# A change to a kernel

A Trainium2 kernel in raw Bass. Each change is traced through the code before it is run; then its result is given, and at the end why.

## The inputs

From the reference program:

~~~python
D_MODEL = 2048
BATCH = 1
SEQ = 256
DEPTH = 2
N_META = 16
GRID_W = 64
EPS = 1e-6
NA_HEADS = 8
NA_DIM = 128
NA_WIDTH = NA_HEADS * NA_DIM
WIN_H = 8
WIN_W = 16
NA_QB = 16
NA_KSPAN = NA_QB + WIN_W
ML_HEADS = 4
ML_QK = 128
ML_V = 256
ML_QK_WIDTH = ML_HEADS * ML_QK
ML_WIDTH = ML_HEADS * ML_V
ML_CHUNK = 64
MIX_WIDTH = NA_WIDTH + ML_WIDTH
EVEN_SIZES = (NA_WIDTH, NA_WIDTH, NA_WIDTH, ML_QK_WIDTH, ML_QK_WIDTH, ML_WIDTH, ML_WIDTH, 4 * ML_HEADS)
EVEN_IN = 3 * NA_WIDTH + 2 * ML_QK_WIDTH + 2 * ML_WIDTH + 4 * ML_HEADS
GLA_HEADS = 4
GLA_DK = 256
GLA_DV = 512
GLA_KW = GLA_HEADS * GLA_DK
GLA_VW = GLA_HEADS * GLA_DV
GLA_RANK = 16
GLA_TAU = 16.0
GLA_CHUNK = 64
ODD_SIZES = (GLA_KW, GLA_KW, GLA_VW, GLA_VW, GLA_RANK, GLA_RANK)
ODD_IN = 2 * GLA_KW + 2 * GLA_VW + 2 * GLA_RANK
D_FF = 5632
CONV_W = 3
N_EVEN = (DEPTH + 1) // 2
N_ODD = DEPTH // 2
kernel_name = 'hybrid_natten_mlstm_gla_encoder'
_drawn_inputs = setup_inputs
def setup_inputs(seed: int = 0) -> dict:
    key = jax.random.key(seed)
    ks = jax.random.split(key, 24)
    nrm = lambda kk, shape, scale: jax.random.normal(kk, shape, jnp.float32) * scale
    gain = lambda kk, shape: 1.0 + nrm(kk, shape, 0.02)
    f_bias = jnp.linspace(3.0, 6.0, ML_HEADS, dtype=jnp.float32)
    zeros_h = jnp.zeros((ML_HEADS,), jnp.float32)
    gate_offset = jnp.concatenate([zeros_h, f_bias, zeros_h, f_bias])
    return {
        'x': nrm(ks[0], (BATCH, SEQ, D_MODEL), 1.0),
        'meta_tokens': nrm(ks[1], (N_META, D_MODEL), 1.0),
        'norm_mix': gain(ks[2], (DEPTH, D_MODEL)),
        'norm_ffn': gain(ks[3], (DEPTH, D_MODEL)),
        'ab_w_in': nrm(ks[4], (N_EVEN, D_MODEL, EVEN_IN), D_MODEL ** -0.5),
        'ab_gate_bias': nrm(ks[5], (N_EVEN, 4 * ML_HEADS), 0.01) + gate_offset,
        'ab_q_gain': gain(ks[6], (N_EVEN, NA_DIM)),
        'ab_k_gain': gain(ks[7], (N_EVEN, NA_DIM)),
        'ab_rel_bias': nrm(ks[8], (N_EVEN, NA_HEADS, 2 * WIN_H - 1, 2 * WIN_W - 1), 0.02),
        'ab_ml_gain': gain(ks[9], (N_EVEN, ML_WIDTH)),
        'ab_w_out': nrm(ks[10], (N_EVEN, MIX_WIDTH, D_MODEL), MIX_WIDTH ** -0.5),
        'c_w_in': nrm(ks[11], (N_ODD, D_MODEL, ODD_IN), D_MODEL ** -0.5),
        'c_gate_up': nrm(ks[12], (N_ODD, 2, GLA_RANK, GLA_KW), GLA_RANK ** -0.5),
        'c_gate_bias': nrm(ks[13], (N_ODD, 2, GLA_KW), 0.1),
        'c_head_gain': gain(ks[14], (N_ODD, GLA_VW)),
        'c_w_out': nrm(ks[15], (N_ODD, GLA_VW, D_MODEL), GLA_VW ** -0.5),
        'ffn_w_up': nrm(ks[16], (DEPTH, D_MODEL, 2 * D_FF), D_MODEL ** -0.5),
        'ffn_conv_w': nrm(ks[17], (DEPTH, CONV_W, 2 * D_FF), CONV_W ** -0.5),
        'ffn_conv_b': nrm(ks[18], (DEPTH, 2 * D_FF), 0.01),
        'ffn_w_down': nrm(ks[19], (DEPTH, D_FF, D_MODEL), D_FF ** -0.5),
    }
def setup_inputs(seed=0):
    import zlib
    import numpy as np
    out = dict(_drawn_inputs(seed))
    spreads = {}
    factors = {'ab_q_gain': 8.0,
     'ab_k_gain': 8.0,
     'ab_rel_bias': 49.058,
     'ab_ml_gain': 5.2,
     'c_gate_bias': 2.868,
     'c_head_gain': 19.691,
     'ffn_conv_b': 5.145,
     'norm_ffn': 4.345}
    for name, (base, spread) in spreads.items():
        noise = np.random.default_rng([zlib.crc32(name.encode()), seed]).standard_normal(out[name].shape)
        drawn = base * np.exp(spread * noise) if base else spread * noise
        out[name] = __import__('jax').numpy.asarray(drawn.astype(out[name].dtype))
    for name, factor in factors.items():
        out[name] = (out[name] * factor).astype(out[name].dtype)
    return out
~~~

## The kernel

This version passes the check below. Parts that the changes do not touch are left out, as marked.

~~~python
import numpy as np
import concourse.bass as bass
from concourse import mybir
from contextlib import ExitStack
F32 = mybir.dt.float32
F32R = mybir.dt.float32r
BF16 = mybir.dt.bfloat16
U16 = mybir.dt.uint16
ALU = mybir.AluOpType
ACT = mybir.ActivationFunctionType
AX = mybir.AxisListType
P = 128
D = 2048
KT = D // P
SEQ, META = 256, 16
T = SEQ + META
Q0 = META - 2
# ... lines 18 to 20 left out
NA_HEADS, ML_HEADS, GLA_HEADS = 8, 4, 4
# ... lines 22 to 55 left out
def build(nc, x, meta_tokens, norm_mix, norm_ffn, ab_w_in, ab_gate_bias, ab_q_gain, ab_k_gain,
# ... lines 57 to 84 left out
    add("gl_out0", c_w_out[0], half, 2, "resid", ready=64, t0=Q0)
    add("gl_out1", c_w_out[0], half, 2, "resid", row0=8, x0=8, ready=72, t0=Q0)
    ffn(1, 80, Q0, META)
# ... lines 88 to 93 left out
    for g, before in zip(gemms[1:], gemms):
# ... lines 95 to 99 left out
    with ctx:
        place = {"at": 16512}
        def sb(name, shape, dt=F32, at=None):
            size = int(np.prod(shape[1:])) * (2 if dt in (BF16, U16) else 4)
            if at is None:
                at = place["at"]
                place["at"] = (at + size + 31) // 32 * 32
            assert at + size <= 229344, (name, at, size)
            return nc.alloc_sbuf_tensor_at(name, shape, dt, offset=at)
        h = sb("h", [P, KT, T])
        act_hi = sb("act_hi", [P, KT, 2, T // 2], F32R)
        act_lo = sb("act_lo", [P, KT, 2, T // 2], F32R)
        raw = sb("raw", [P, 4, 4 * 256])
# ... lines 113 to 119 stand in the diff
        lmask_at = place["at"] - KT * (GATES + LRS) * 4
        lmask = sb("lmask", [P, 7, P], BF16, at=lmask_at)
        tail_at = place["at"]
        tail = sb("tail", [P, T])
# ... lines 124 to 127 left out
        zone = place["at"]
        TB = T * 4
        GE = 48 * T + 3 * D
        proj_all = sb("proj_all", [P, GE + 8 * T], at=zone)
        proj = proj_all[:, 0:48 * T].rearrange("p (k t) -> p k t", t=T)
        v_tok = sb("v_tok", [P, 3, D], at=zone + 48 * TB)
        M = zone + 48 * TB + 3 * D * 4
        row_c = sb("row_c", [P, 2, T], at=M)
        row_f = sb("row_f", [ML_HEADS, 2, T], at=M + 2 * TB)
        row_l = sb("row_l", [ML_HEADS, 2, T], at=M + 4 * TB)
        row_b = sb("row_b", [ML_HEADS, 2, T], at=M + 6 * TB)
        row_m = sb("row_m", [ML_HEADS, 2, T], at=M + 8 * TB)
        ml_x = sb("ml_x", [P, 2, T], at=M + 2 * TB)
        ml_p = sb("ml_p", [P, 2, T], at=M + 4 * TB)
        ml_ptt = sb("ml_ptt", [P, 2, T], at=M + 6 * TB)
        ml_ptr = sb("ml_ptr", [P, T], F32R, at=M + 8 * TB)
        ml_raw = sb("ml_raw", [META, T], at=M + 17 * TB)
        vm_ml = sb("vm_ml", [META, 2, P], at=zone + 4 * TB)
        ml_sum = sb("ml_sum", [P, T], at=M + 9 * TB)
# ... lines 147 to 152 stand in the diff
        row_r = sb("row_r", [P, 2, T], F32R, at=zone + 2 * TB)
        strip = sb("strip", [P, 2, SW], at=M + 10 * TB)
        selrow = sb("selrow", [P, ML_HEADS, P], at=M + 10 * TB + 2 * SW * 4)
        cols = sb("cols", [P, 3, 2, 2, ML_HEADS], at=M + 10 * TB + 2 * SW * 4 + 2048)
        den = sb("den", [P, 8], at=M + 10 * TB + 2 * SW * 4 + 2048 + 192)
        y_ml = sb("y_ml", [P, 8, T], at=zone + 32 * TB)
        q_rev = sb("q_rev", [P, NA_HEADS, 2 * P], at=zone + 24 * TB)
        sq2 = sb("sq2", [P, 2, 2, T], at=M + 2 * TB)
        rt2 = sb("rt2", [P, 2, T], at=M + 10 * TB)
        na_s = sb("na_s", [P, 2, T], at=M + 6 * TB)
        na_p = sb("na_p", [P, 2, T], at=M + 8 * TB)
        pt = sb("pt", [P, 2, 2, T], at=zone + 40 * TB)
        bias = sb("bias", [P, 4, T], at=zone + 44 * TB)
        pt_r = sb("pt_r", [P, 2, T], F32R, at=M + 14 * TB)
        pt_raw = sb("pt_raw", [META, 2, T], at=M + 10 * TB)
        vm_na = sb("vm_na", [META, 2, P], at=M + 12 * TB)
        na_m = sb("na_m", [META, NA_HEADS, META], at=M + 16 * TB)
        na_mt = sb("na_mt", [META, NA_HEADS, META], at=M + 16 * TB + NA_HEADS * META * 4)
# ... lines 171 to 176 stand in the diff
        ge = sb("ge", [P, 2, 2, T], at=zone + 40 * TB)
        gl_e = proj_all[:, GE:GE + 8 * T].rearrange("p (s k j t) -> p s k j t", s=2, k=2, j=2)
        at_t = sb("at_t", [P, 2, 2, T], at=M + 8 * TB)
        at_m = sb("at_m", [P, 2, T], at=M + 12 * TB)
        at_r = sb("at_r", [P, T], F32R, at=M + 18 * TB)
        v_r = sb("v_r", [P, D], F32R, at=zone + 48 * TB)
# ... lines 183 to 189 left out
        kc = sb("kc", [P, 2, 2, T], at=M + 14 * TB)
        MT = max(PARTS)
        g_both = sb("g_both", [P, MT, 2, 2, T // 2], F32R, at=zone)
        g_hi, g_lo = g_both[:, :, 0, :, :], g_both[:, :, 1, :, :]
        acc = sb("acc", [P, 2, 2, T], at=zone + 2 * MT * TB)
        sg = sb("sg", [P, 2, T], at=zone + (2 * MT + 4) * TB)
        gp = sb("gp", [P, 2, T], at=zone + (2 * MT + 6) * TB)
        un = sb("un", [P, 2, 2, T], at=zone + (2 * MT + 8) * TB)
        sq = sb("sq", [P, KT, T], at=zone + 48 * TB)
        tok = sb("tok", [P, 2, D], at=zone)
        tok_m = sb("tok_m", [P, 2, P], at=zone + 16 * TB)
        meta_g = sb("meta_g", [P, KT, META], at=zone + 24 * TB)
        ssq = sb("ssq", [P, 3], at=zone + 25 * TB)
        squared = sb("squared", [P, 2, D], at=zone + 30 * TB)
        squared_m = sb("squared_m", [P, 2 * P], at=zone + 26 * TB)
        stage = sb("stage", [P, 9, P], at=M)
        ostage = sb("ostage", [P, 2, D], at=zone + 48 * TB)
        ostage_b = sb("ostage_b", [P, 256], at=zone + 48 * TB + 2 * D * 4)
        ps = ctx.enter_context(nc.psum_tensor("ps", [P, 8, 512], F32))
        pm = [ps[:, 4 + b, :] for b in range(4)]
        names = {}
        def S(name):
            if name not in names:
                names[name] = ctx.enter_context(nc.semaphore(name))
            return names[name]
        landed = [S(f"weights_landed{j}") for j in range(4)]
        all_sems = """const_done ones_done half_in hi_half split_half meta_done meta_hi meta_ready ssq_ready ssq_spread gain_in param_in conv_in tail_in c_tail_in meta_in gup_in hi_done split_done used bank_free u_ready conv_mid gates_done
            silu_done mid_done mid_split act_chain dve_chain pool_chain xT_done h_dve h_act par_done par_evac
            sq_ready sq_added ss_ready rt_ready rs_ready x_hi act_ready n_ready tail_high tail_split tail_done tail_evac
            vt_done vt_copied qk_sq qk_ss qk_rt qk_ready rq_rt bias_ready
            na_scores na_biased na_max na_exp na_norm na_ptdone na_ptcopied na_pv na_stored mask_done tail_added
# ... lines 221 to 227 stand in the diff
            S(n)
        def bcast(ap, n, at=1):
            dims = [list(v) for v in ap.ap]
            dims.insert(at, [0, n])
            return bass.AP(ap.tensor, ap.offset, dims)
        def parted(ap):
            dims = [list(v) for v in ap.ap]
            step, n = dims.pop()
            return bass.AP(ap.tensor, ap.offset, dims + [[step, 2], [2 * step, n // 2]])
        def strided(ap, dims):
            return bass.AP(ap.tensor, ap.offset, [list(ap.ap[0])] + dims)
# ... lines 239 to 254 left out
        def total_of(ap, l, right):
# ... lines 256 to 262 left out
            return bass.AP(v.tensor, v.offset, dims)
# ... lines 264 to 270 left out
        def woven(hd, j, t0, n, H):
# ... lines 272 to 274 left out
            return bass.AP(proj_all, x0, dims if H == 1 else dims + [[1, H]])
# ... lines 276 to 278 left out
            return proj[:, (2 * hd + e) if e < 2 else (8 + 2 * hd + e - 2), :]
        E_ML, E_NA = list(range(32, 40)), list(range(16, 24))
        GL_TICKS = 80
        GL_VT = {4 * (k + 1): (2 * k, 2 * k + 1) for k in range(8)}
# ... lines 283 to 290 stand in the diff
        def before(t, table):
            return sum((len(v) if isinstance(v, tuple) else 1) for q, v in table.items() if q < t)
        NORM_V = [V_MIX, V_FFN, V_MIX + KT, V_FFN + KT]
        NORM_READY = [0, 32, 48, 80]
# ... lines 295 to 308 left out
        MIX0, UNIT, PER_HEAD = 15, 3, 9
        WEIGH0 = MIX0 + 11
# ... lines 311 to 317 left out
        WEIGH_AT = {t + 4: n // 2 for t, n in NA_AT.items() if n % 2}
# ... lines 319 to 321 left out
        def at_tick(t, start, every, count):
            n = (t - start) // every
            return n if (t - start) % every == 0 and 0 <= n < count else None
# ... lines 325 to 336 left out
        def _(sp):
# ... lines 338 to 358 left out
            for p in range(KT // 2):
                c0, n = 2 * p * P, 2 * P
                sp.dma_start(tok[:, :, c0:c0 + n],
                             bass.AP(x.tensor, x.offset + c0, [[D, P], [P * D, 2], [1, n]])).then_inc(S(f"tok_in{p}"), 16)
# ... lines 363 to 367 left out
            for v, n in ((norm_ffn, 32), (ab_ml_gain, 8), (c_head_gain, 16), (ab_q_gain, 1), (ab_k_gain, 1), (c_gate_bias, 16)):
                sp.dma_start(stage[at:at + n, 8, :], bass.AP(v.tensor, v.offset, [[P, n], [1, P]])).then_inc(S("param_in"), 16)
# ... lines 370 to 386 left out
        def _(pool):
            chain = Chain(pool, S("pool_chain"))
            g_ = nc.gpsimd
# ... lines 390 to 394 left out
            g_.memset(v_r[:, 1024:2048].bitcast(F32), 0.0).then_inc(S("pads"), 1)
# ... lines 396 to 402 left out
            g_.memset(row_c[:, :, :], 0.0).then_inc(S("pads"), 1)
            chain.link(g_.memset(selrow[:, :, :], 0.0))
            chain.link(g_.affine_select(out=selrow[:, :, :], in_=selrow[:, :, :], compare_op=ALU.not_equal, fill=1.0, base=0,
                                        pattern=[[-1, ML_HEADS], [0, P]], channel_multiplier=1))
            g_.affine_select(out=selrow[:, :, :], in_=selrow[:, :, :], compare_op=ALU.not_equal, fill=1.0, base=-ROW_LO,
                             pattern=[[-1, ML_HEADS], [0, P]], channel_multiplier=1).then_inc(S("sel_done"), 1)
            pool.wait_ge(S("ml_cols"), 1)
            g_.memset(ml_ptr[:, :].bitcast(F32), 0.0).then_inc(S("pads"), 1)
            pool.wait_ge(S("pads"), 3)
            def v_low(n, v):
                pool.wait_ge(S("vt_copied"), n + 1)
                c = VT_COL[n]
                g_.tensor_tensor(v_r[32:32 + META, c:c + P], v[:, n % 2, :], v_r[0:META, c:c + P].bitcast(F32),
                                 ALU.subtract).then_inc(S("v_low"), 1)
                pool.wait_ge(S("v_low"), n + 1)
            for t in range(QK_FIRST):
                for n, _ in EVEN_VT.get(t - 1, ()):
                    v_low(n, vm_ml)
                hd = at_tick(t, WEIGH0 - 1, PER_HEAD, ML_HEADS)
                if hd is not None:
                    pool.wait_ge(S("ml_ptcopied"), 3 * hd + 3)
                    g_.tensor_tensor(ml_ptr[64:64 + META, :], ml_raw[:, :], ml_ptr[0:META, :].bitcast(F32),
                                     ALU.subtract).then_inc(S("ml_ptlow"), 1)
                    pool.wait_ge(S("ml_ptlow"), hd + 1)
                hd = at_tick(t, WEIGH0 + 1, PER_HEAD, ML_HEADS)
                if hd is not None:
# ... lines 429 to 434 stand in the diff
            chain.link(g_.memset(winmask[:, :], 0.0))
            for half_ in range(2):
                w = winmask[64 * half_:64 * half_ + 64, 0:GRID_W - WIN_W]
                chain.link(g_.affine_select(out=w, in_=w, compare_op=ALU.is_ge, fill=NEG,
# ... lines 439 to 441 left out
                chain.link(g_.affine_select(out=w, in_=w, compare_op=ALU.is_gt, fill=NEG,
                                            base=(GRID_W - 1) + WIN_W // 2 - WIN_W, pattern=[[-1, GRID_W - WIN_W]],
                                            channel_multiplier=-1))
            for b in range(4):
                chain.link(g_.memset(bias[:, b, 0:META], 0.0))
            def biased(n):
                pool.wait_ge(S(f"bias_in{n % 4}"), 32 * (n // 4 + 1))
                b = bias[:, n % 4, META:T].rearrange("p (r c) -> p r c", r=ROWS)
                g_.tensor_tensor(b, b, bcast(winmask[:, :], ROWS), ALU.add).then_inc(S("bias_ready"), 1)
# ... lines 451 to 453 left out
            for t in range(META0, EVEN_TICKS):
# ... lines 455 to 458 left out
                if t in WEIGH_AT:
# ... lines 460 to 463 left out
                    g_.tensor_tensor(pt_r[64:64 + META, hd % 2, :], pt_raw[:, hd % 2, :], pt_r[0:META, hd % 2, :].bitcast(F32),
                                     ALU.subtract).then_inc(S("na_ptlow"), 1)
                    pool.wait_ge(S("na_ptlow"), hd + 1)
            pool.wait_ge(S("ss_ready"), 3)
            g_.memset(at_m[:, :, :], 0.0)
            g_.memset(at_r[:, :].bitcast(F32), 0.0)
            g_.memset(v_r[:, :].bitcast(F32), 0.0).then_inc(S("pads"), 1)
            pool.wait_ge(S("tail_done"), 2)
            for l in range(7):
                H = LEVELS[l][1]
                m = lmask[:, l, :]
                for d in range(2):
                    hf = m.rearrange("p (g b) -> p g b", b=2 * H)[:, :, (0 if d else H):(H if d else 2 * H)]
                    lo = H if d else 0
                    chain.link(g_.memset(hf, 1.0))
                    chain.link(g_.affine_select(out=hf, in_=hf, compare_op=ALU.is_ge, fill=0.0, base=-lo,
                                                pattern=[[-2 * H, P // (2 * H)], [0, H]], channel_multiplier=1))
                    g_.affine_select(out=hf, in_=hf, compare_op=ALU.is_ge, fill=0.0, base=lo + H - 1,
                                     pattern=[[2 * H, P // (2 * H)], [0, H]],
                                     channel_multiplier=-1).then_inc(S("lmask_done"), 1)
            chain.link(g_.memset(qv_mask[:, 0:2], 1.0))
            g_.affine_select(out=qv_mask[:, 0:2], in_=qv_mask[:, 0:2], compare_op=ALU.is_ge, fill=0.0, base=META - 3,
                             pattern=[[0, 2]], channel_multiplier=-1)
            g_.tensor_scalar(qv_mask[:, 2:4], ident[0:META, META - 2:META], 2.0, None, ALU.mult)
            g_.tensor_copy(qv_mask[:, 4:5], ident[0:META, META - 1:META])
            g_.tensor_copy(qv_mask[:, 5:6], ident[0:META, META - 2:META - 1]).then_inc(S("qv_mask_done"), 1)
            for t in range(GL_TICKS):
                for n in GL_VT.get(t - 1, ()):
                    v_low(16 + n, vm)
                if t in AT_SPLIT:
                    hd = AT_SPLIT[t]
                    pool.wait_ge(S("gl_ah"), hd + 1)
# ... lines 496 to 501 stand in the diff
                pool.wait_ge(S("po_sq"), 4 + hd + 1)
                a, b = bc[:, 0, 2 * hd:2 * hd + 2, Q0:T], bc[:, 1, 2 * hd:2 * hd + 2, Q0:T]
                chain.link(g_.tensor_tensor(a, a, b, ALU.add))
                g_.tensor_tensor(a[:, 0, :], a[:, 0, :], a[:, 1, :], ALU.add).then_inc(S("po_sum"), 1)
        @block.scalar
        def _(act):
            chain = Chain(act, S("act_chain"))
            A = nc.scalar.activation
            act.dma_start(stage[0:32, 8, :], bass.AP(norm_mix.tensor, norm_mix.offset, [[P, 32], [1, P]])).then_inc(S("gain_in"), 16)
            act.dma_start(tok_m[:, :, :], bass.AP(meta_tokens.tensor, meta_tokens.offset, [[2 * P, P], [1, 2 * P]])).then_inc(S("meta_in"), 16)
            def load_tail(w, c0, n, o, arrived):
                act.dma_start(tail_w[:, :, o:o + n], bass.AP(w.tensor, w.offset + c0,
# ... lines 514 to 657 left out
            def vt_copy(n, b):
# ... lines 659 to 667 left out
                A(v_tok[:, 1:3, c:c + P], strided(pm[b], [[P, 2], [1, P]]), ACT.Copy).then_inc(S("vt_copied"), 1)
            def load_bias(n):
# ... lines 670 to 672 left out
                for rr in range(2):
# ... lines 674 to 676 left out
                    act.dma_start(dst, bass.AP(ab_rel_bias.tensor, off, [[1, GRID_W], [31, ROWS], [1, GRID_W]])).then_inc(S(f"bias_in{n % 4}"), 16)
            def even():
                M_ = ML_HEADS
                for t in range(EVEN_TICKS):
# ... lines 681 to 708 left out
                    hd = at_tick(t, CB0 + 1, 1, M_)
                    if hd is not None:
# ... lines 711 to 714 left out
                    u = at_tick(t, MIX0 + 4, UNIT, 3 * M_)
                    if u is not None:
                        t0, tn = TILES[u % 3]
                        act.wait_ge(S("ml_ptdone"), u + 1)
                        if u % 3 == 0 and u:
                            act.wait_ge(S("ml_pv"), u // 3)
# ... lines 721 to 727 left out
                        A(ml_ptt[:, :, t0:t0 + tn], strided(pm[3], [[P, 2], [1, tn]]), ACT.Copy).then_inc(S("ml_ptcopied"), 1)
                    hd = at_tick(t, WEIGH0 + 1, PER_HEAD, M_)
                    if hd is not None:
                        act.wait_ge(S("ml_pv"), hd + 1)
                        A(y_ml[:, 2 * hd:2 * hd + 2, :], ps[:, 4:6, 0:T], ACT.Copy).then_inc(S("ml_stored"), 1)
                        act.wait_ge(S("ml_stored"), hd + 1)
# ... lines 734 to 740 stand in the diff
                            act.wait_ge(S("ml_normed"), hd)
                        A(e_rr[:, :], pm[0][:, 0:T], ACT.Sqrt, bias=eps[:, 0:1], scale=1.0 / 256).then_inc(S("po_rt"), 1)
                    if t in SIGMOID:
# ... lines 744 to 746 left out
                        A(o_, o_, ACT.Sigmoid).then_inc(S("po_gate"), 1)
                    u = at_tick(t, MIX0 + 1, UNIT, 3 * M_)
                    if u is not None:
# ... lines 750 to 758 left out
                    if t in QK_AT:
                        k = QK_AT[t]
                        if k == 0:
                            act.wait_ge(S("ml_used"), 3 * M_)
# ... lines 763 to 777 left out
                    if n is not None:
                        if n == 0:
                            act.wait_ge(S("ml_made"), 8)
# ... lines 781 to 824 left out
                    for k in Y_SPLIT.get(t, ()):
                        act.wait_ge(S("used"), 8 * (G["ml_out"]["it0"] - 1) + 5 + k // 4)
                        act.wait_ge(S("ml_made"), k + 1)
# ... lines 828 to 904 left out
            def gla():
                act.wait_ge(S("bank_free"), 2 + G["v_in"]["gr0"])
                for t in range(GL_TICKS):
                    for n in GL_VT.get(t - 1, ()):
                        vt_copy(16 + n, 2 + n % 2)
                    if t - 1 in WEIGH:
                        n = WEIGH[t - 1]
                        act.wait_ge(S("gl_pv"), n + 1)
                        A(o_tile(n)[:, Q0:T], pm[2 + n % 2][:, Q0:T], ACT.Copy).then_inc(S("gl_stored"), 1)
                    if t in AT_SPLIT:
# ... lines 915 to 920 left out
                        A(at_r[0:META, Q0:T], at_m[0:META, hd % 2, Q0:T], ACT.Copy)
                        A(at_r[32:32 + META, Q0:T], at_m[0:META, hd % 2, Q0:T], ACT.Copy).then_inc(S("gl_ah"), 1)
                    if t in SILU:
                        hd = SILU[t]
                        act.wait_ge(S("bank_free"), 2 + G["v_in"]["gr0"] + 8 + 2 * (hd + 1))
                        g4 = proj[:, 32 + 4 * hd:36 + 4 * hd, Q0:T]
                        A(g4, g4, ACT.Silu).then_inc(S("po_gate"), 1)
                    if t in SQUARE:
                        hd = SQUARE[t]
                        act.wait_ge(S("gl_stored"), 4 * hd + 4)
                        for j in range(2):
# ... lines 932 to 937 stand in the diff
                        A(bc[:, 0, 2 * hd, Q0:T], pm[2 + hd % 2][:, Q0:T], ACT.Sqrt, bias=eps[:, 1:2],
                          scale=1.0 / (512 * GLA_SCALE ** 2)).then_inc(S("po_rt"), 1)
                    if t in HEAD_AT:
                        hd = HEAD_AT.index(t)
# ... lines 942 to 956 left out
            def high(k):
                act.wait_ge(S("n_ready"), k + 1)
                act.wait_ge(S("used"), 8 * (G["gl_out0"]["it0"] - 1) + 5 + k // 4)
                A(act_hi[:, k, :, Q0 // 2:], parted(o_tile(k)[:, Q0:T]), ACT.Copy).then_inc(S("x_hi"), 1)
# ... lines 961 to 992 left out
        def _(dve):
# ... lines 994 to 996 left out
            V.memset(ones[:, :], 1.0).then_inc(S("ones_done"), 1)
# ... lines 998 to 1003 left out
            def lo(g, it, s):
                kc = g["ks"][s % g["gs"]]
                dve.wait_ge(S("hi_done"), (it + g["it0"]) * 8 + (s + 1))
                V.tensor_tensor(w_lo[:, s % 4, 0:kc * 256], raw[:, s % 4, 0:kc * 256],
                                w_hi[:, s % 4, 0:kc * 256].bitcast(F32), ALU.subtract).then_inc(S("split_done"), 1)
# ... lines 1009 to 1119 left out
            def norm_low(n, k):
                v0, base = NORM_V[n], NORM_READY[n]
                dve.wait_ge(S("x_hi"), base + k + 1)
                V.scalar_tensor_tensor(act_lo[:, k, :, :], parted(h[:, k, :]), vec[:, v0 + k:v0 + k + 1], act_hi[:, k, :, :].bitcast(F32),
                                       ALU.mult, ALU.subtract).then_inc(S("act_ready"), 1)
# ... lines 1125 to 1153 left out
            def norm_side(n):
                soon = n in SOON
                for t in range(5 if soon else 6):
# ... lines 1157 to 1163 left out
                    if t == 5 and n in (0, 2):
                        o, w = (0, GATES) if n == 0 else (GATES, LRS)
                        dve.wait_ge(S("tail_high"), n // 2 + 1)
                        V.tensor_tensor(tail_st[:, :, LRS:LRS + w], tail_w[:, :, o:o + w], tail_st[:, :, 0:w].bitcast(F32),
                                        ALU.subtract).then_inc(S("tail_split"), 1)
                    yield
                if n == 2:
                    dve.wait_ge(S("gup_high"), 1)
                    V.tensor_tensor(gup_r[LRS:2 * LRS, :, :], gup[0:LRS, :, :], gup_r[0:LRS, :, :].bitcast(F32),
                                    ALU.subtract).then_inc(S("gup_split"), 1)
# ... lines 1174 to 1177 left out
                if n in (0, 2):
# ... lines 1179 to 1187 left out
                    if n == 2:
                        dve.wait_ge(S("tail_rhigh"), 1)
                        V.tensor_tensor(tail_r[2 * LRS:3 * LRS, :], tail[0:LRS, :], tail_r[0:LRS, :].bitcast(F32),
                                        ALU.subtract).then_inc(S("tail_rsplit"), 1)
# ... lines 1192 to 1205 left out
            def mix_p(u):
# ... lines 1207 to 1220 left out
                if u >= 1:
                    dve.wait_ge(S("ml_ptdone"), u)
# ... lines 1223 to 1230 left out
            def meta_queries():
# ... lines 1232 to 1236 left out
                V.tensor_tensor(na_m[:, :, :], na_m[:, :, :], bcast(mx, META, 2), ALU.subtract).then_inc(S("nm_max"), 1)
# ... lines 1238 to 1255 left out
                V.tensor_scalar(na_p[:, n % 2, :], na_p[:, n % 2, :], c, None, ALU.mult).then_inc(S("na_norm"), 1)
            def low(hd):
                dve.wait_ge(S("x_hi"), 24 + hd + 1)
# ... lines 1259 to 1265 stand in the diff
                        dve.wait_ge(S("ml_forget"), 32)
                        dve.wait_ge(S("ml_input"), 32)
                        link(V.scalar_tensor_tensor(row_l[:, :, :], row_f[:, :, :], 0.0, row_l[:, :, :], ALU.min, ALU.subtract))
                        V.tensor_tensor_scan(turn(row_b, 0), one, turn(row_l, 0), 0.0, ALU.mult, ALU.add)
                        link(V.tensor_tensor_scan(turn(row_b, 1), one, turn(row_l, 1), 0.0, ALU.mult, ALU.add))
                        V.tensor_tensor(row_c[0:ML_HEADS, :, :], row_c[0:ML_HEADS, :, :], row_b[:, :, :], ALU.subtract).then_inc(S("ml_c"), 1)
                        dve.wait_ge(S("ml_c"), 1)
                    if t == 5:
                        V.tensor_tensor_scan(turn(row_m, 0), one, turn(row_c[0:ML_HEADS, :, :], 0), 0.0, ALU.mult, ALU.max)
                        link(V.tensor_tensor_scan(turn(row_m, 1), one, turn(row_c[0:ML_HEADS, :, :], 1), 0.0, ALU.mult, ALU.max))
                        link(V.scalar_tensor_tensor(row_l[:, :, :], row_b[:, :, :], -1.0, row_m[:, :, :], ALU.mult, ALU.subtract))
                        V.tensor_scalar(row_m[:, :, :], row_m[:, :, :], -1.0, None, ALU.mult).then_inc(S("ml_nm"), 1)
                    if t == 7:
                        dve.wait_ge(S("row_high"), 1)
                        V.tensor_tensor(row_r[ROW_LO:ROW_LO + ML_HEADS, :, :], row_c[0:ML_HEADS, :, :],
                                        row_r[0:ML_HEADS, :, :].bitcast(F32), ALU.subtract).then_inc(S("row_split"), 1)
                    if t == MIX0:
                        dve.wait_ge(S("ml_colc"), 1)
                        dve.wait_ge(S("mask_done"), 2)
                    u = at_tick(t, MIX0 + 2, UNIT, 3 * ML_HEADS)
                    if u is not None:
                        mix_p(u)
# ... lines 1288 to 1294 stand in the diff
                        for k in (2 * hd, 2 * hd + 1):
                            ins = V.scalar_tensor_tensor(y_ml[:, k, :], y_ml[:, k, :], vec[:, V_ML + k:V_ML + k + 1], e_rr[:, :],
                                                         ALU.mult, ALU.mult)
                        ins.then_inc(S("ml_normed"), 1)
                    if t in GATED:
                        hd = GATED[t]
                        dve.wait_ge(S("ml_normed"), hd + 1)
                        dve.wait_ge(S("po_gate"), hd + 1)
                        for k in (2 * hd, 2 * hd + 1):
                            V.tensor_tensor(y_ml[:, k, :], y_ml[:, k, :], proj[:, 40 + k, :], ALU.mult).then_inc(S("ml_made"), 1)
# ... lines 1305 to 1318 left out
                    for k in Y_SPLIT.get(t, ()):
                        dve.wait_ge(S("x_hi"), KT + k + 1)
                        V.tensor_tensor(act_lo[:, k, :, :], parted(y_ml[:, k, :]), act_hi[:, k, :, :].bitcast(F32),
                                        ALU.subtract).then_inc(S("act_ready"), 1)
# ... lines 1323 to 1325 left out
            def decays():
                for p in range(GLA_HEADS):
# ... lines 1328 to 1343 left out
                    V.scalar_tensor_tensor(b2, b2, 0.0, ge[:, :, :, :], ALU.min, ALU.subtract).then_inc(S("gu_min"), 1)
# ... lines 1345 to 1459 left out
            def make(k):
                hd = k // 4
                rr, o = bc[:, 0, 2 * hd, Q0:T], o_tile(k)[:, Q0:T]
                if k % 4 == 0:
                    dve.wait_ge(S("po_rt"), 4 + hd + 1)
                    dve.wait_ge(S("po_gate"), 4 + hd + 1)
                    link(V.reciprocal(rr, rr))
                link(V.scalar_tensor_tensor(o, o, vec[:, V_GLA + k:V_GLA + k + 1], rr, ALU.mult, ALU.mult))
                V.tensor_tensor(o, o, proj[:, 32 + k, Q0:T], ALU.mult).then_inc(S("n_ready"), 1)
            def low_gla(k):
                dve.wait_ge(S("x_hi"), 64 + k + 1)
                V.tensor_tensor(act_lo[:, k, :, Q0 // 2:], parted(o_tile(k)[:, Q0:T]), act_hi[:, k, :, Q0 // 2:].bitcast(F32),
                                ALU.subtract).then_inc(S("act_ready"), 1)
            def first_low(p):
                for k in (2 * p, 2 * p + 1):
                    dve.wait_ge(S("x_hi"), k + 1)
                    V.scalar_tensor_tensor(act_lo[:, k, :, META // 2:], parted(ps[:, PAIR_BANK[p] + k % 2, 0:SEQ]), vec[:, V_MIX + k:V_MIX + k + 1],
                                           act_hi[:, k, :, META // 2:].bitcast(F32), ALU.mult, ALU.subtract).then_inc(S("act_ready"), 1)
            def first_half(b):
                dve.wait_ge(S("hi_done" if b else "hi_half"), 1)
                c = 512 * b
                V.tensor_tensor(w_lo[:, 0, c:c + 512], raw[:, 0, c:c + 512], w_hi[:, 0, c:c + 512].bitcast(F32),
                                ALU.subtract).then_inc(S("split_done" if b else "split_half"), 1)
# ... lines 1483 to 1493 left out
            for p in range(KT // 2):
                if p:
                    first_low(p)
                if p == 0:
                    dve.wait_ge(S("meta_done"), 2)
                    dve.wait_ge(S("meta_hi"), 1)
                    V.tensor_tensor(act_lo[:, :, :, 0:META // 2], parted(meta_g[:, :, :]), act_hi[:, :, :, 0:META // 2].bitcast(F32),
                                    ALU.subtract).then_inc(S("meta_ready"), 1)
# ... lines 1502 to 1539 left out
        def _(pe):
            mm = nc.tensor.matmul
# ... lines 1542 to 1627 left out
            def norm_side(n):
# ... lines 1629 to 1636 left out
                mm(pm[0][:, 0:T], ones[:, :], sq[:, 0, :], start=True, stop=True).then_inc(S("ss_ready"), 1)
# ... lines 1638 to 1669 left out
            def even():
                gr = G["na_in"]["gr0"]
                for t in range(EVEN_TICKS):
# ... lines 1673 to 1694 left out
                    u = at_tick(t, MIX0, UNIT, 3 * ML_HEADS)
                    if u is not None:
# ... lines 1697 to 1702 left out
                        mm(pm[2][:, 0:T], proj[:, 24 + hd, t0:t0 + P], proj[:, 28 + hd, :], start=True, stop=True).then_inc(S("ml_scores"), 1)
                    hd = at_tick(t, WEIGH0, PER_HEAD, ML_HEADS)
                    if hd is not None:
                        pe.wait_ge(S("vt_copied"), 8 if hd else 4)
                        pe.wait_ge(S("ml_ptcopied"), 3 * hd + 3)
                        if hd == 0:
                            pe.wait_ge(S("ml_cbk"), ML_HEADS)
                        else:
                            pe.wait_ge(S("po_rt"), hd)
# ... lines 1712 to 1714 left out
                        ins.then_inc(S("ml_pv"), 1)
                    u = at_tick(t, MIX0 + 3, UNIT, 3 * ML_HEADS)
                    if u is not None:
                        tn = TILES[u % 3][1]
                        pe.wait_ge(S("ml_pn"), u + 1)
                        if u >= 1:
                            pe.wait_ge(S("ml_ptcopied"), u)
                        b = pm[3]
# ... lines 1723 to 1732 stand in the diff
                        if k:
                            pe.wait_ge(S("qk_rt"), k)
                        else:
                            pe.wait_ge(S("ml_ptcopied"), 3 * ML_HEADS)
                        mm(pm[2][:, 0:T], ones[:, :], sq2[:, k % 2, 1, :], start=True, stop=True)
                        for tt, (t0, tn) in enumerate(TILES):
                            x_ = sq2[:, k % 2, 0, t0:t0 + P]
                            c = k if tt == 0 else 8 + 2 * k + tt - 1
                            ins = mm(pm[3][:, c:c + 1], x_, ones[:, 0:1], start=True, stop=True)
                        ins.then_inc(S("qk_ss"), 1)
                    for n, b in EVEN_VT.get(t, ()):
# ... lines 1744 to 1747 left out
                        if n < 2:
                            pe.wait_ge(S("ml_cbk"), ML_HEADS)
                        elif n < 4:
                            pe.wait_ge(S("vt_copied"), n - 1)
                        elif n < 8:
                            pe.wait_ge(S("ml_stored"), 1)
                            pe.wait_ge(S("vt_copied"), n)
                        elif n < 10:
                            pe.wait_ge(S("po_rt"), ML_HEADS)
# ... lines 1757 to 1771 left out
                    if t in NA_AT:
# ... lines 1773 to 1779 left out
                        mm(pm[n % 2][:, 0:T], q_rev[:, hd, t0 - META:t0 - META + P], proj[:, 8 + hd, :], start=True, stop=True).then_inc(S("na_scores"), 1)
# ... lines 1781 to 1789 left out
                    if t in WEIGH_AT:
# ... lines 1791 to 1796 left out
                        pe.wait_ge(S("vt_copied"), sum(len(v) for q, v in EVEN_VT.items() if q < t))
# ... lines 1798 to 1814 left out
            def gram(o, l0, ln, r0, rn, L, R):
                for j in range(2):
                    ins = mm(o, L[:, j, l0:l0 + ln], R[:, j, r0:r0 + rn], start=(j == 0), stop=(j == 1))
                return ins
            def gram_woven(o, hd, i, t0, n):
                L = merged(hd, i)
                for j in range(2):
                    ins = mm(o, L[:, j, t0:t0 + n], woven(hd, j, t0, n, LEVELS[i - 1][1]), start=(j == 0), stop=(j == 1))
                return ins
            def gla():
                pe.wait_ge(S("bank_free"), 2 + G["v_in"]["gr0"])
                pe.wait_ge(S("gu_x"), GLA_HEADS)
                for t in range(GL_TICKS):
                    if t in UNIT_AT:
                        unit(UNIT_AT[t])
                    if t in GL_VT or t in WEIGH or t in SUMMED:
                        pe.wait_ge(S("vt_copied"), 16 + before(t, GL_VT))
                        pe.wait_ge(S("gl_stored"), before(t, WEIGH))
                        pe.wait_ge(S("po_rt"), ML_HEADS + before(t, SUMMED))
# ... lines 1834 to 1836 left out
                    if t in WEIGH:
# ... lines 1838 to 1840 left out
                        o, v0 = pm[2 + n % 2][:, Q0:T], n * P
                        weigh(o, v0, at_t[:, hd % 2, :, Q0:T], at_r[:, Q0:T],
                              (("gl_al", hd + 1), ("v_low", 16 + n + 1))).then_inc(S("gl_pv"), 1)
                    if t in SUMMED:
# ... lines 1845 to 1852 stand in the diff
                if u >= 2:
                    pe.wait_ge(S("gl_cp"), u - 1)
                if i == 0:
                    L, R = left_of(hd, "k"), left_of(hd, "q")
# ... lines 1857 to 1867 left out
                elif H == META:
                    for j in range(2):
                        mm(b[:, 0:T - QV0], km[:, META * j:META * j + P], rq[:, j, QV0:T], start=(j == 0), stop=(j == 1))
# ... lines 1871 to 1956 left out
~~~

## The check

Each version is built for the chip and then run in the instruction-level simulator with its race detector on. The run must end, and the outputs must be finite and agree with the reference within bounds. A version can fail by a data race, a semaphore race, a deadlock, NaN or inf, wrong values, a read of memory that it has not written, or a refusal by the build. The simulator fills memory that was never written with NaN and refuses most reads of bytes that still belong to an earlier tile.

## Change 1, to the kernel above

~~~diff
--- before.py
+++ after.py
@@ -113,7 +113,8 @@
         w_hi = sb("w_hi", [P, 4, 4 * 256], F32R)
         w_lo = sb("w_lo", [P, 4, 4 * 256], F32R)
         ident = sb("ident", [P, P])
-        ones = sb("ones", [P, P])
+        ones_r = sb("ones_r", [P, P], F32R)
+        ones = ones_r[:, :].bitcast(F32)
         vec = sb("vec", [P, V_N])
         conv = sb("conv", [P, 2, 4, 2 * FT])
         tail_w = sb("tail_w", [P, KT, GATES + LRS])
@@ -147,6 +148,7 @@
         tail_st = sb("tail_st", [P, KT, 2 * LRS], F32R, at=M + 5 * TB)
         tail_t = sb("tail_t", [LRS, T], at=M + 9 * TB)
         e_sq = sb("e_sq", [P, 2, T], at=M)
+        e_parts = sb("e_parts", [P, 2, T], F32R, at=M)
         e_rr = sb("e_rr", [P, T], at=M + 16 * TB)
         SW = META + 2 * P + P + META
         sel_r = sb("sel_r", [P, ML_HEADS, P], F32R, at=zone)
@@ -171,6 +173,7 @@
         col = sb("col", [P, 64], at=M)
         winmask = sb("winmask", [P, GRID_W], at=M + 256)
         bc = sb("bc", [P, 2, 8, T], at=zone + 16 * TB)
+        bc_r = sb("bc_r", [P, 2, 8, T], F32R, at=zone + 16 * TB)
         gup = sb("gup", [P, 2, 8 * P], at=zone + 32 * TB)
         gup_r = sb("gup_r", [P, 2, 8 * P], F32R, at=zone + 64 * TB)
         tail_r = sb("tail_r", [P, T], F32R, at=M + 3 * TB)
@@ -221,7 +224,7 @@
             last_used last_added out_last sel_copied row_high row_split gup_high gup_split tail_rhigh tail_rsplit v_low ml_ptlow na_ptlow gl_ah gl_al
             nm_scores nm_max nm_exp nm_norm nm_ptdone nm_ptcopied
             pads ml_forget ml_input ml_c ml_cbk ml_ln ml_nm ml_en ml_cols ml_colc ml_cb ml_scores ml_x_done ml_w_done ml_pn ml_used
-            ml_ptdone ml_ptcopied ml_pv ml_stored ml_normed ml_made po_sq po_sum po_ss po_rt po_gate
+            ml_ptdone ml_ptcopied ml_pv ml_stored ml_normed ml_made po_sq po_sum po_high po_low po_ss po_rt po_gate
             gu_mm gu_x gu_neg gu_ln gu_min b_done gl_kc gl_km gl_up gl_g gl_cp gl_pv gl_stored
             lmask_done qv_mask_done out_done out_evac out_sent sel_done""".split()
         for n in all_sems:
@@ -283,8 +286,8 @@
         WEIGH = {21: 0, 22: 1, 23: 2, 25: 3, 33: 4, 34: 5, 35: 6, 36: 7, 45: 8, 46: 9, 47: 10, 48: 11,
                  56: 12, 57: 13, 58: 14, 59: 15}
         AT_SPLIT = {a + 2 * NL + 2: hd for hd, a in enumerate(HEAD_AT)}
-        SQUARE = {26: 0, 37: 1, 49: 2, 60: 3}
-        SUMMED = {t + 1: hd for t, hd in SQUARE.items()}
+        SQUARE = {27: 0, 37: 1, 49: 2, 60: 3}
+        SUMMED = {t + 2: hd for t, hd in SQUARE.items()}
         SILU = {42: 0, 48: 1, 56: 2, 64: 3}
         MAKE = {t0 + k: n0 + k for t0, n0 in ((44, 0), (50, 4), (57, 8), (65, 12)) for k in range(4)}
         HIGH = {61: range(0, 4), 62: range(4, 8), 66: (8, 9), 67: (10, 11), 69: (12, 13), 70: (14, 15)}
@@ -429,6 +432,11 @@
                     pool.wait_ge(S("po_sq"), hd + 1)
                     g_.tensor_tensor(e_sq[:, 0, :], e_sq[:, 0, :], e_sq[:, 1, :], ALU.add).then_inc(S("po_sum"), 1)
                     pool.wait_ge(S("po_sum"), hd + 1)
+                hd = at_tick(t, WEIGH0 + 2, PER_HEAD, ML_HEADS)
+                if hd is not None:
+                    pool.wait_ge(S("po_high"), hd + 1)
+                    g_.tensor_tensor(e_parts[:, 0, :], e_sq[:, 0, :], e_parts[:, 1, :].bitcast(F32), ALU.subtract).then_inc(S("po_low"), 1)
+                    pool.wait_ge(S("po_low"), hd + 1)
             pool.wait_ge(S("ml_made"), 8)
             g_.memset(v_r[:, 0:1024].bitcast(F32), 0.0)
             g_.memset(pt_r[:, :, :].bitcast(F32), 0.0).then_inc(S("pads"), 1)
@@ -496,6 +504,11 @@
                     g_.tensor_tensor(at_r[64:64 + META, Q0:T], at_m[0:META, hd % 2, Q0:T], at_r[0:META, Q0:T].bitcast(F32),
                                      ALU.subtract).then_inc(S("gl_al"), 1)
                     pool.wait_ge(S("gl_al"), hd + 1)
+                if t - 1 in SQUARE:
+                    hd = SQUARE[t - 1]
+                    pool.wait_ge(S("po_high"), 4 + hd + 1)
+                    g_.tensor_tensor(bc_r[:, 0, 2 * hd, Q0:T], bc[:, 0, 2 * hd, Q0:T], bc_r[:, 0, 2 * hd + 1, Q0:T].bitcast(F32),
+                                     ALU.subtract).then_inc(S("po_low"), 1)
                 if t not in SQUARE:
                     continue
                 hd = SQUARE[t]
@@ -734,7 +747,11 @@
                         if hd:
                             act.wait_ge(S("po_ss"), hd)
                         A(e_sq[:, :, :], y_ml[:, 2 * hd:2 * hd + 2, :], ACT.Square).then_inc(S("po_sq"), 1)
-                    hd = at_tick(t, WEIGH0 + 3, PER_HEAD, M_)
+                    hd = at_tick(t, WEIGH0 + 2, PER_HEAD, M_)
+                    if hd is not None:
+                        act.wait_ge(S("po_sum"), hd + 1)
+                        A(e_parts[:, 1, :], e_sq[:, 0, :], ACT.Copy).then_inc(S("po_high"), 1)
+                    hd = at_tick(t, WEIGH0 + 4, PER_HEAD, M_)
                     if hd is not None:
                         act.wait_ge(S("po_ss"), hd + 1)
                         if hd:
@@ -932,6 +949,10 @@
                             b = 2 * hd if j == 0 else 8 + 2 * hd
                             ins = A(bc[:, j, 2 * hd:2 * hd + 2, Q0:T], proj[:, b:b + 2, Q0:T], ACT.Square, scale=GLA_SCALE)
                         ins.then_inc(S("po_sq"), 1)
+                    if t - 1 in SQUARE:
+                        hd = SQUARE[t - 1]
+                        act.wait_ge(S("po_sum"), 4 + hd + 1)
+                        A(bc_r[:, 0, 2 * hd + 1, Q0:T], bc[:, 0, 2 * hd, Q0:T], ACT.Copy).then_inc(S("po_high"), 1)
                     if t - 1 in SUMMED:
                         hd = SUMMED[t - 1]
                         act.wait_ge(S("po_ss"), 4 + hd + 1)
@@ -1259,7 +1280,7 @@
                 V.tensor_tensor(act_lo[:, 8 + hd, :, :], parted(ntmp[:, hd % 4, :]), act_hi[:, 8 + hd, :, :].bitcast(F32),
                                 ALU.subtract).then_inc(S("act_ready"), 1)
             def even():
-                one = bass.AP(ones, 0, [[P, ML_HEADS], [0, T]])
+                one = strided(ones[0:ML_HEADS, 0:1], [[0, T]])
                 for t in range(EVEN_TICKS):
                     if t == 4:
                         dve.wait_ge(S("ml_ln"), 1)
@@ -1288,7 +1309,7 @@
                     u = at_tick(t, MIX0, UNIT, 3 * ML_HEADS)
                     if u is not None:
                         mix_x(u)
-                    hd = at_tick(t, WEIGH0 + 4, PER_HEAD, ML_HEADS)
+                    hd = at_tick(t, WEIGH0 + 5, PER_HEAD, ML_HEADS)
                     if hd is not None:
                         dve.wait_ge(S("po_rt"), hd + 1)
                         link(V.reciprocal(e_rr[:, :], e_rr[:, :]))
@@ -1723,10 +1744,11 @@
                         tr(b[0:META, 2 * P:2 * P + tn], ml_sum[0:tn, 0:META], ident[0:tn, 0:tn])
                         tr(b[:, 0:tn], ml_sum[0:tn, META:META + P], ident[0:tn, 0:tn])
                         tr(b[:, P:P + tn], ml_sum[0:tn, META + P:T], ident[0:tn, 0:tn]).then_inc(S("ml_ptdone"), 1)
-                    hd = at_tick(t, WEIGH0 + 2, PER_HEAD, ML_HEADS)
+                    hd = at_tick(t, WEIGH0 + 3, PER_HEAD, ML_HEADS)
                     if hd is not None:
-                        pe.wait_ge(S("po_sum"), hd + 1)
-                        mm(pm[0][:, 0:T], ones[:, :], e_sq[:, 0, :], start=True, stop=True).then_inc(S("po_ss"), 1)
+                        pe.wait_ge(S("po_low"), hd + 1)
+                        mm(pm[0][:, 0:T], ones_r[:, :], e_parts[:, 1, :], start=True, stop=False)
+                        mm(pm[0][:, 0:T], ones_r[:, :], e_parts[:, 0, :], start=False, stop=True).then_inc(S("po_ss"), 1)
                     if t - 1 in QK_AT:
                         k = QK_AT[t - 1]
                         pe.wait_ge(S("qk_sq"), k + 1)
@@ -1845,8 +1867,9 @@
                         squares(SUMMED[t])
                     yield
             def squares(hd):
-                pe.wait_ge(S("po_sum"), 4 + hd + 1)
-                mm(pm[2 + hd % 2][:, Q0:T], ones[:, :], bc[:, 0, 2 * hd, Q0:T], start=True, stop=True).then_inc(S("po_ss"), 1)
+                pe.wait_ge(S("po_low"), 4 + hd + 1)
+                mm(pm[2 + hd % 2][:, Q0:T], ones_r[:, :], bc_r[:, 0, 2 * hd + 1, Q0:T], start=True, stop=False)
+                mm(pm[2 + hd % 2][:, Q0:T], ones_r[:, :], bc_r[:, 0, 2 * hd, Q0:T], start=False, stop=True).then_inc(S("po_ss"), 1)
             def unit(u):
                 hd, i = units[u]
                 b = pm[u % 2]
~~~

### Trace

**Step 1. The hunks.**
- a. `ones` becomes an F32 view of a new F32R tensor `ones_r`, same size.
- b. New `e_parts` [P, 2, T] F32R at `M`, over the bytes of `e_sq`.
- c. New `bc_r` F32R at `zone + 16 * TB`, over `bc`.
- d. New semaphores `po_high`, `po_low`.
- e. `SQUARE` head 0 moves from 26 to 27; `SUMMED` becomes +2: {29, 39, 51, 62}.
- f. Pool, mLSTM, tick `WEIGH0 + 2`: writes `e_parts[:, 0]`.
- g. Pool, GLA, tick SQUARE+1: writes `bc_r[:, 0, 2hd]`.
- h. ACT, mLSTM: Copy into `e_parts[:, 1]`; the Sqrt moves to `WEIGH0 + 4`.
- i. ACT, GLA: Copy into `bc_r[:, 0, 2hd+1]`.
- j. DVE: `one` is built through `strided`.
- k. DVE: the normalisation moves to `WEIGH0 + 5`.
- l. PE, mLSTM: two matmuls into `pm[0]` at `WEIGH0 + 3`.
- m. PE, GLA: two matmuls into `pm[2 + hd % 2]`.

**Step 2. `ones` and `one`.** The view shares the tensor `ones_r`, and `V.memset(ones[:, :], 1.0)` fills all of it. 1.0 is exact in either type. `strided(ones[0:4, 0:1], [[0, T]])` keeps dim 0 as [128, 4] and appends [0, 272], which is the old pattern. `ones` is now an AP, and its printed uses slice it again, as `proj` is sliced. Whether the build wants the writer of an F32R matmul operand to write F32R: the Trainium skill does not say. The printed memsets of `v_r` and `ml_ptr` write through `.bitcast(F32)`, so this write has a form the build accepts. No SBUF is added.

**Step 3. mLSTM data chain.** `WEIGH0` = 26, so head hd starts at B = 26 + 9hd (26, 35, 44, 53).
- B+1: ACT Square gives `po_sq` = hd+1. The Pool add gives `po_sum` = hd+1.
- B+2: ACT waits `po_sum`, reads slot 0, writes slot 1 as F32R, `po_high` = hd+1. Pool's read of slot 1 is complete by then. Pool waits `po_high`, writes slot 0 = sum − high, `po_low` = hd+1.
- B+3: PE waits `po_low`, which implies `po_high`.

Does the next Square overwrite bytes PE still reads? `act.wait_ge(S("po_ss"), hd)` precedes it. `po_ss` sits on the second matmul, and the Trainium skill, "TensorE: Matmul & The Clock Gate", states that matmuls start and end in program order. Both slots are released by that one increment.

**Step 4. Names over the same bytes.** PE reads `e_parts[:, 1]` (written by ACT under that name) and `e_parts[:, 0]` (written by Pool under that name). Pool reads `e_sq[:, 0]` before its own in-place write, element for element at the same addresses. Does anything read `e_sq` after `e_parts` took the bytes? The next access is the Square, a write of both slots. In GLA, `bc_r` slots 2hd+1 and 2hd are written over `Q0:T` and read over `Q0:T`. The Sqrt then writes `bc[:, 0, 2hd, Q0:T]` before `make` reads it as `rr`. Every printed read has a writer of the same name.

**Step 5. Accumulation.** The pair is start=True, then start=False, onto identical columns of one bank, adjacent in PE's stream. Widths are 272 and 258 (`Q0` = 14), both even and below 512. Both operands are F32R. ones·high + ones·low gives the earlier sum.

**Step 6. `pm[0]` in mLSTM.** The weigh at B writes banks 4 and 5. ACT copies them at B+1 and waits `ml_stored`; the chain `po_sq` → `po_low` orders the new matmuls after that copy. The Sqrt reads at B+4 after `po_ss`, and the next weigh at B+9 waits `po_rt` ≥ hd + 1. Transposes n = 8 and 9 wait `po_rt` ≥ 4, produced at ACT tick 57. The ticks of `EVEN_VT` are left out. A cycle would need ACT to wait, before its tick 57 Sqrt, on that transpose; `vt_copy` runs one tick after the PE tick, so it arises only for a transpose at tick 56 or earlier. PE's own `po_ss` for head 3 was at tick 55 and is now at 56. In the passing code the transpose had to follow `po_ss` at 55, and the `EVEN_VT` block follows it in the body, so tick 55 was possible on PE, but its `vt_copy` at ACT tick 56 is not printed in position. Transposes n = 4..7 into an unprinted bank rest on `ml_stored` and `vt_copied`. No printed line shows a conflict.

**Step 7. Other mLSTM waits.** The Sqrt of head hd at B+4 waits `ml_normed` ≥ hd, given at DVE tick B−4. DVE at B+5 waits `po_rt`, given at B+4. `GATED` waits `ml_normed` ≥ hd+1 on DVE itself, so its tick must be at least B+5; the same tick works, since the normalisation block stands first. `GATED` is left out. Pool's `for t in range(QK_FIRST)` must include tick 55 for `po_low` = 4; `QK_FIRST` is left out. It already covered 54.

**Step 8. GLA counts.** Offsets are 4: `po_high` and `po_low` reach 5..8.

| hd | Square | Copy, low | matmul | Sqrt |
|---|---|---|---|---|
| 0 | 27 | 28 | 29 | 30 |
| 1 | 37 | 38 | 39 | 40 |
| 2 | 49 | 50 | 51 | 52 |
| 3 | 60 | 61 | 62 | 63 |

Each wait is met by an earlier tick, or by ACT in the same tick (Pool's `po_high`). Pool's `gl_ah` wait precedes its `po_high` wait, and ACT increments them in that order. `gl_stored` ≥ 4, 8, 12, 16 comes at ACT ticks 26, 37, 49, 60, before each Square.

**Step 9. GLA Pool ordering.** The added subtract reads `bc[:, 0, 2hd]`, written by Pool's previous add. `po_high` follows ACT's wait on `po_sum`, so that add is complete. ACT's overwrite of slot 2hd+1 also follows `po_sum`. No self-wait follows `po_low`. Does a later Pool instruction touch those bytes? The next head uses slots 2hd+2 and 2hd+3, disjoint. The Sqrt's write follows `po_ss`. Each increment of `po_low` follows a `po_high` that depends on the earlier `po_ss`, because ACT's Sqrt of the previous head precedes the next Square.

**Step 10. `pm[2]` and `pm[3]` in GLA.** PE at a `GL_VT`, `WEIGH` or `SUMMED` tick waits for all earlier users: `vt_copied`, `gl_stored`, `po_rt`. `GL_VT` ticks are 4..32 in steps of 4.
- Tick 29: waits `vt_copied` ≥ 16+14 = 30, from ACT tick 29; PE's transposes ran at 28. Met.
- Tick 32: waits `po_rt` ≥ 5, from ACT tick 30.
- Ticks 39, 51, 62 coincide with no `WEIGH` or `GL_VT` tick.
- Tick 45 needs `po_rt` ≥ 6 (tick 40); tick 56 needs 7 (tick 52).

With `SQUARE` at 26 the sum would have met `GL_VT` at 28; the move to 27 avoids that. `MAKE` starts at 44, 50, 57, 65 and needs the Sqrts of ticks 30, 40, 52, 63, all earlier.

**Step 11. Weighing.** No printed line shows a race, a cycle or an unwritten read. The riskiest new access is PE's read of `bc_r[:, 0, 2 * hd + 1]` and `bc_r[:, 0, 2 * hd]`, closed by `pe.wait_ge(S("po_low"), 4 + hd + 1)`. The remaining risk lies in the unprinted `GATED`, `QK_FIRST` and `EVEN_VT` ticks and in the build's handling of `ones_r`. The forecast is a pass.

Verdict before the run: it passes the check (chance of passing: 66 in 100).

### Result

The version failed with a data race.

~~~text
RaceCondition: Serialization hazard (Pool instruction with Q7 core 2 writing SBUF partitions 32-47 then Pool instruction with Q7 core 0 writing SBUF partitions 32-47): the earlier instruction is Pool instruction #145 and engine Pool is only synchronized with Pool instructions through #144 when the current instruction issues; two Q7 cores both reading, or both writing, the same 16 SBUF partitions at the same time can corrupt data and hang the Pool engine (seen on trn2 hardware). Make the Pool engine wait for the earlier instruction's completion before it issues the current one.
Earlier instruction:
I-2174 :  PL TensorTensor wait:S[po_high]>=5 out=[dt.float32r@bc_r_107_set+14:[[4352, 128], [1, 258]]] in=[dt.float32@bc_106_set+14:[[4352, 128], [1, 258]], dt.float32@bc_r_107_set+286:[[4352, 128], [1, 258]]] op=AluOpType.subtract  update:S[po_low]++1
Current instruction:
I-2176 :  PL TensorTensor wait:S[vt_copied]>=29 out=[dt.float32r@v_r_115_set+67072:[[2048, 16], [1, 128]]] in=[dt.float32@vm_116_set:[[256, 16], [1, 128]], dt.float32@v_r_115_set+1536:[[2048, 16], [1, 128]]] op=AluOpType.subtract  update:S[v_low]++1
~~~

## Trying a fix

The earlier instruction is the new GLA subtract: it waits `po_high` >= 5, which is head 0 at Pool tick 28, and writes slot 2hd of `bc_r` on 128 partitions. Its core 2 writes partitions 32-47. The current one is `v_low(28)` at tick 29, from `GL_VT[28]` = (12, 13); it waits `vt_copied` >= 29 and writes `v_r[32:32 + META]`, where core 0 serves 32-47. `vt_copied` = 29 can come before PE has waited `po_low` >= 5, so nothing orders the subtract's end before `v_low`. Step 9 saw that no self-wait follows `po_low`, but looked only for shared bytes. Pool must wait for `po_low` at 4 + hd + 1, as the mLSTM branch and the other Pool splits do. Placed directly after the subtract, the wait covers all four heads and whatever follows.

~~~diff
--- before.py
+++ after.py
@@ -510,4 +510,5 @@
                     g_.tensor_tensor(bc_r[:, 0, 2 * hd, Q0:T], bc[:, 0, 2 * hd, Q0:T], bc_r[:, 0, 2 * hd + 1, Q0:T].bitcast(F32),
                                      ALU.subtract).then_inc(S("po_low"), 1)
+                    pool.wait_ge(S("po_low"), 4 + hd + 1)
                 if t not in SQUARE:
                     continue
~~~

The mLSTM heads bring `po_low` to 4 and the GLA subtracts to 5..8, so each new wait is met by the instruction before it and can close no cycle. `v_low(28)` then issues after the subtract has ended. The preceding add is closed by `po_high`, which follows `po_sum`. No space is added. The remaining risk is a later fault that this stop hid, such as a left-out tick or the values; the mLSTM part has already been passed by the build. Chance of passing: 88 in 100.

The patched version passed the check.

The pass confirms that the missing wait on `po_low` was the fault, and that no second one hid behind it in the check; the patched version was not run on a chip. The patch cures it and keeps all of the change. It gives up the overlap of cores between the subtract and the next Pool instruction. "already been passed by the build" says little about the mLSTM part: the race detector works in the run, not in the build, and the message shows only where the race check stopped.

## Why change 1 failed

Two Q7 cores must not both read, or both write, the same 16 partitions at once, even at disjoint bytes. The rule comes from the message. The Trainium skill, "GPSIMD Engine Reference", says consecutive Pool instructions are no barrier between cores.

The GLA `po_sum` add has no self-wait in the original kernel either. There `SUMMED` was 27 for head 0, so PE's tick 28 waited `po_rt` ≥ 5, which chained the add to `vt_copied`. Now it waits only for 4.

The trace in hindsight. Step 9 reached the place and closed it too early, with "The next head uses slots 2hd+2 and 2hd+3, disjoint." That sentence is true, but disjoint bytes do not rule out this hazard, and the step never named the next Pool instruction, `v_low(28)`.

Step 10 listed waits from tick 29 on and left out those of PE tick 28, where the `po_rt` threshold fell from 5 to 4.

Step 6's "A cycle would need ACT to wait" is false: a transpose with n of 8 or 9 at tick 55 or earlier would block PE before its own `po_ss` at 56, with no ACT wait on that transpose needed. Step 11's "No printed line shows a race" is false, and the access it called riskiest, PE's read, was sound. Step 8's table recounts correctly. The patched version passed, so the unprinted ticks held no further fault that the check could find.

To carry over. For an added GpSimd instruction, name by tick the Pool instructions before and after it that no wait yet separates from it. Count the Q7 cores from each operand's start partition. Where different cores of two such instructions would both read, or both write, the same 16 partitions, check that a wait, direct or through a chain, covers the earlier one's completion before the later one issues, even where the bytes are disjoint.
